# Ordering of the Pool-queue DMAs that build the first weight sum in `s_one`

A Trainium2 kernel in raw Bass, reviewed for correctness before it was run.

## The reference

~~~python
import jax, jax.numpy as jnp
from jax import lax
import numpy as np
D_MODEL = 2048
BATCH = 1
SEQ = 512
DEPTH = 1
DEC_BATCH = 8
DEC_SEQ = 1
PAST_LEN = 2048
PAGE_SIZE = 128
N_HEADS = 16
N_KV_HEADS = 2
HEAD_DIM = 64
GROUP = N_HEADS // N_KV_HEADS
ATTN_WIDTH = N_HEADS * HEAD_DIM
KV_WIDTH = N_KV_HEADS * HEAD_DIM
WINDOW = 128
BLOCK = WINDOW
ROPE_THETA = 10000.0
CONV_WIDTH = D_MODEL // 2
CONV_K = 3
D_FF = 5632
PLE_DIM = 256
RMS_EPS = 1e-6
IN_COLS = ATTN_WIDTH + 2 * KV_WIDTH + 3 * CONV_WIDTH + 2 * D_MODEL
kernel_name = "hybrid_swa_sink_shortconv_convffn_step"
def rmsnorm(x, g):
    xf = x.astype(jnp.float32)
    y = xf * lax.rsqrt(jnp.mean(xf * xf, axis=-1, keepdims=True) + RMS_EPS)
    return (y * g.astype(jnp.float32)).astype(x.dtype)
def rope(x, pos):
    half = HEAD_DIM // 2
    inv = ROPE_THETA ** (-jnp.arange(half, dtype=jnp.float32) / half)
    ang = pos.astype(jnp.float32)[:, None] * inv[None, :]
    cos = jnp.cos(ang)[None, :, None, :]
    sin = jnp.sin(ang)[None, :, None, :]
    xf = x.astype(jnp.float32)
    x1, x2 = xf[..., :half], xf[..., half:]
    return jnp.concatenate([x1 * cos - x2 * sin, x2 * cos + x1 * sin], axis=-1).astype(x.dtype)
def causal_dwconv(u, prev, w):
    full = jnp.concatenate([prev.astype(u.dtype), u], axis=1)
    T = u.shape[1]
    out = w[0] * full[:, 0:T]
    for k in range(1, CONV_K):
        out = out + w[k] * full[:, k:k + T]
    return out, full[:, -(CONV_K - 1):]
def sink_attention(q, k, v, mask, sinks):
    scale = HEAD_DIM ** -0.5
    s = jnp.einsum('nbqkgd,nbckd->nbkgqc', q, k).astype(jnp.float32) * scale
    s = jnp.where(mask[None, :, None, None], s, -jnp.inf)
    sink = sinks.astype(jnp.float32).reshape(N_KV_HEADS, GROUP)[None, None, :, :, None, None]
    sink = jnp.broadcast_to(sink, s.shape[:-1] + (1,))
    pr = jax.nn.softmax(jnp.concatenate([s, sink], axis=-1), axis=-1)[..., :-1]
    return jnp.einsum('nbkgqc,nbckd->nbqkgd', pr.astype(v.dtype), v)
def window_attention_prompt(q, k, v, sinks):
    N, T = q.shape[:2]
    nb = T // BLOCK
    qb = q.reshape(N, nb, BLOCK, N_KV_HEADS, GROUP, HEAD_DIM)
    kb = k.reshape(N, nb, BLOCK, N_KV_HEADS, HEAD_DIM)
    vb = v.reshape(N, nb, BLOCK, N_KV_HEADS, HEAD_DIM)
    def with_prev(xb):
        prev = jnp.pad(xb[:, :-1], ((0, 0), (1, 0), (0, 0), (0, 0), (0, 0)))
        return jnp.concatenate([prev, xb], axis=2)
    qi = jnp.arange(BLOCK)[:, None]
    ci = jnp.arange(2 * BLOCK)[None, :]
    rel = BLOCK + qi - ci
    band = (rel >= 0) & (rel < WINDOW)
    blk = jnp.arange(nb)[:, None, None]
    mask = band[None] & ((blk > 0) | (ci >= BLOCK)[None])
    o = sink_attention(qb, with_prev(kb), with_prev(vb), mask, sinks)
    return o.reshape(N, T, ATTN_WIDTH)
def window_attention_sample(q, k, v, buf_k, buf_v, sinks):
    N, T = q.shape[:2]
    kf = jnp.concatenate([buf_k.astype(k.dtype), k], axis=1)
    vf = jnp.concatenate([buf_v.astype(v.dtype), v], axis=1)
    qpos = PAST_LEN + jnp.arange(T)
    kpos = PAST_LEN - WINDOW + jnp.arange(WINDOW + T)
    rel = qpos[:, None] - kpos[None, :]
    mask = ((rel >= 0) & (rel < WINDOW))[None]
    o = sink_attention(q.reshape(N, 1, T, N_KV_HEADS, GROUP, HEAD_DIM), kf[:, None], vf[:, None], mask, sinks)
    return o.reshape(N, T, ATTN_WIDTH), kf[:, -WINDOW:], vf[:, -WINDOW:]
def layer(x, p, pos, prev_k, prev_v, prev_conv, prev_ffn, w, prompt):
    (g_mix_pre, g_mix_post, g_ffn_pre, g_ffn_post, w_in, sinks, conv_w, w_attn_branch,
     w_conv_branch, b_gate, w_o, w_ffn_up, ffn_conv_w, ffn_conv_b, w_ffn_down, w_ple, w_ple_gate) = w
    N, T = x.shape[:2]
    h = rmsnorm(x, g_mix_pre)
    proj = h @ w_in
    splits = [ATTN_WIDTH, ATTN_WIDTH + KV_WIDTH, ATTN_WIDTH + 2 * KV_WIDTH,
              ATTN_WIDTH + 2 * KV_WIDTH + CONV_WIDTH, ATTN_WIDTH + 2 * KV_WIDTH + 2 * CONV_WIDTH,
              ATTN_WIDTH + 2 * KV_WIDTH + 3 * CONV_WIDTH, ATTN_WIDTH + 2 * KV_WIDTH + 3 * CONV_WIDTH + D_MODEL]
    q, k, v, cb, cc, cu, ga, gb = jnp.split(proj, splits, axis=-1)
    q = rope(q.reshape(N, T, N_HEADS, HEAD_DIM), pos)
    k = rope(k.reshape(N, T, N_KV_HEADS, HEAD_DIM), pos)
    v = v.reshape(N, T, N_KV_HEADS, HEAD_DIM)
    if prompt:
        a = window_attention_prompt(q, k, v, sinks)
        new_k, new_v = k[:, -WINDOW:], v[:, -WINDOW:]
        prev_conv = jnp.zeros((N, CONV_K - 1, CONV_WIDTH), x.dtype)
        prev_ffn = jnp.zeros((N, CONV_K - 1, D_FF), x.dtype)
    else:
        a, new_k, new_v = window_attention_sample(q, k, v, prev_k, prev_v, sinks)
    conv_out, new_conv = causal_dwconv(cc * cu, prev_conv, conv_w)
    b_out = cb * conv_out
    branch_a = a @ w_attn_branch
    branch_b = b_out @ w_conv_branch
    merged = jax.nn.sigmoid(ga + b_gate[0]) * branch_a + jax.nn.sigmoid(gb + b_gate[1]) * branch_b
    x = x + rmsnorm(merged @ w_o, g_mix_post)
    h2 = rmsnorm(x, g_ffn_pre)
    up, gt = jnp.split(h2 @ w_ffn_up, 2, axis=-1)
    uc, new_ffn = causal_dwconv(up, prev_ffn, ffn_conv_w)
    f = (jax.nn.gelu(uc + ffn_conv_b, approximate=True) * gt) @ w_ffn_down
    x = x + rmsnorm(f, g_ffn_post)
    x = x + jax.nn.sigmoid(x @ w_ple_gate) * (p @ w_ple)
    return x, new_k, new_v, new_conv, new_ffn
def setup_inputs(seed: int = 0) -> dict:
    key = jax.random.key(seed)
    ks = jax.random.split(key, 26)
    f32 = jnp.float32
    def nrm(k, shape, scale=1.0):
        return jax.random.normal(k, shape, f32) * scale
    def gain(k):
        return 1.0 + 0.05 * jax.random.normal(k, (DEPTH, D_MODEL), f32)
    return {
        "x_prompt": nrm(ks[0], (BATCH, SEQ, D_MODEL)),
        "x_sample": nrm(ks[1], (DEC_BATCH, DEC_SEQ, D_MODEL)),
        "state_attn_k": nrm(ks[2], (DEPTH, DEC_BATCH, WINDOW, N_KV_HEADS, HEAD_DIM)),
        "state_attn_v": nrm(ks[3], (DEPTH, DEC_BATCH, WINDOW, N_KV_HEADS, HEAD_DIM)),
        "state_conv": nrm(ks[4], (DEPTH, DEC_BATCH, CONV_K - 1, CONV_WIDTH)),
        "state_ffn_conv": nrm(ks[5], (DEPTH, DEC_BATCH, CONV_K - 1, D_FF)),
        "p_prompt": nrm(ks[6], (DEPTH, BATCH, SEQ, PLE_DIM)),
        "p_sample": nrm(ks[7], (DEPTH, DEC_BATCH, DEC_SEQ, PLE_DIM)),
        "norm_mix_pre": gain(ks[8]),
        "norm_mix_post": gain(ks[9]),
        "norm_ffn_pre": gain(ks[10]),
        "norm_ffn_post": gain(ks[11]),
        "w_in": nrm(ks[12], (DEPTH, D_MODEL, IN_COLS), D_MODEL ** -0.5),
        "attn_sinks": nrm(ks[13], (DEPTH, N_HEADS), 0.5),
        "conv_w": nrm(ks[14], (DEPTH, CONV_K, CONV_WIDTH), CONV_K ** -0.5),
        "w_attn_branch": nrm(ks[15], (DEPTH, ATTN_WIDTH, D_MODEL), ATTN_WIDTH ** -0.5),
        "w_conv_branch": nrm(ks[16], (DEPTH, CONV_WIDTH, D_MODEL), CONV_WIDTH ** -0.5),
        "b_gate": nrm(ks[17], (DEPTH, 2, D_MODEL), 0.02),
        "w_o": nrm(ks[18], (DEPTH, D_MODEL, D_MODEL), D_MODEL ** -0.5),
        "w_ffn_up": nrm(ks[19], (DEPTH, D_MODEL, 2 * D_FF), D_MODEL ** -0.5),
        "ffn_conv_w": nrm(ks[20], (DEPTH, CONV_K, D_FF), CONV_K ** -0.5),
        "ffn_conv_b": nrm(ks[21], (DEPTH, D_FF), 0.02),
        "w_ffn_down": nrm(ks[22], (DEPTH, D_FF, D_MODEL), D_FF ** -0.5),
        "w_ple": nrm(ks[23], (DEPTH, PLE_DIM, D_MODEL), PLE_DIM ** -0.5),
        "w_ple_gate": nrm(ks[24], (DEPTH, D_MODEL, D_MODEL), D_MODEL ** -0.5),
    }
def reference(x_prompt, x_sample, state_attn_k, state_attn_v, state_conv, state_ffn_conv,
              p_prompt, p_sample, norm_mix_pre, norm_mix_post, norm_ffn_pre, norm_ffn_post,
              w_in, attn_sinks, conv_w, w_attn_branch, w_conv_branch, b_gate, w_o,
              w_ffn_up, ffn_conv_w, ffn_conv_b, w_ffn_down, w_ple, w_ple_gate):
    pos_prompt = jnp.arange(SEQ, dtype=jnp.int32)
    pos_sample = PAST_LEN + jnp.arange(DEC_SEQ, dtype=jnp.int32)
    xp, xs = x_prompt, x_sample
    kp_l, vp_l, cp_l, fp_l = [], [], [], []
    ks_l, vs_l, cs_l, fs_l = [], [], [], []
    for i in range(DEPTH):
        w = (norm_mix_pre[i], norm_mix_post[i], norm_ffn_pre[i], norm_ffn_post[i], w_in[i],
             attn_sinks[i], conv_w[i], w_attn_branch[i], w_conv_branch[i], b_gate[i], w_o[i],
             w_ffn_up[i], ffn_conv_w[i], ffn_conv_b[i], w_ffn_down[i], w_ple[i], w_ple_gate[i])
        xp, kp, vp, cp, fp = layer(xp, p_prompt[i], pos_prompt, None, None, None, None, w, True)
        xs, kss, vss, css, fss = layer(xs, p_sample[i], pos_sample, state_attn_k[i], state_attn_v[i],
                                       state_conv[i], state_ffn_conv[i], w, False)
        kp_l.append(kp); vp_l.append(vp); cp_l.append(cp); fp_l.append(fp)
        ks_l.append(kss); vs_l.append(vss); cs_l.append(css); fs_l.append(fss)
    new_k_p = jnp.stack(kp_l, 0)
    new_v_p = jnp.stack(vp_l, 0)
    new_c_p = jnp.stack(cp_l, 0)
    new_f_p = jnp.stack(fp_l, 0)
    new_k_s = jnp.stack(ks_l, 0)
    new_v_s = jnp.stack(vs_l, 0)
    new_c_s = jnp.stack(cs_l, 0)
    new_f_s = jnp.stack(fs_l, 0)
    return (xp, xs, new_k_p, new_v_p, new_c_p, new_f_p, new_k_s, new_v_s, new_c_s, new_f_s)
_drawn_inputs = setup_inputs
def setup_inputs(seed=0):
    import zlib
    import numpy as np
    out = dict(_drawn_inputs(seed))
    spreads = {}
    factors = {'attn_sinks': 8.0, 'b_gate': 8.0, 'ffn_conv_b': 5.062}
    for name, (base, spread) in spreads.items():
        noise = np.random.default_rng([zlib.crc32(name.encode()), seed]).standard_normal(out[name].shape)
        drawn = base * np.exp(spread * noise) if base else spread * noise
        out[name] = __import__('jax').numpy.asarray(drawn.astype(out[name].dtype))
    for name, factor in factors.items():
        out[name] = (out[name] * factor).astype(out[name].dtype)
    return out
~~~

## The kernel before

This version failed with a data race:

~~~text
RaceCondition: Single-core race (core 0)
WRITE(s_one_57) without proper synchronization with prior op READ(s_one_57) which is Activation instruction #852, but this WRITE is only synchronized with Activation instructions through #850. The current op is SDMA packets on SWDGE queue 0 (qPoolDynamic) engines 0,1,2,3,4,5,6,7,8,9,10,11,12,13,14,15 (#44 on engine 0).
Prior Instruction I-15254 : ACT Activation wait:S[s1_dma]>=32 out=[dt.float32r@v_hi_58_set+1536:[[2048, 128], [1, 512]]] in=[dt.float32@s_one_57_set+512:[[1024, 128], [1, 512]], 0, 1, 0] func=ActivationFunctionType.Copy  update:S[v_hi_rdy]++1
Current Instruction I-28624 :  PL DMACopy wait:S[s2_done]>=68 out=[dt.float32@s_one_57_set:[[1024, 128], [1, 1024]]] in=[dt.float32@in_sstream_set+23330816:[[1024, 128], [1, 1024]]] queue=qPoolDynamic mode=Copy oob_is_err=True cce_op=AluOpType.bypass single_packet=False ant_dge_precooked=False  update:S[s1_load]+=16
~~~

Parts that the change does not touch are left out, as marked.

~~~python
from contextlib import ExitStack
import concourse.bass as bass
from concourse import mybir
import numpy as np
P = 128
D = 2048
KD = D // P
TP, TS = 512, 8
T = TP + TS
HALF = T // 2
HD, NH, NKV, GRP = 64, 16, 2, 8
KA = NH * HD // P
FF = 5632
KF = FF // P
PLE = 256
KP = PLE // P
BLK = 128
NB = TP // BLK
EPS = 1e-6
SCALE = HD ** -0.5
KH = 8
U_Q, U_CONV, U_SIG = 2, 6, 18
U_O, N_O = 32, KD // 2
U_UP = U_O + KD // 2
U_DOWN = U_UP + KF
DOWN_NK = (8, 8, 6)
U_GATE = U_DOWN + 8 * 3
U_END = U_GATE + KD // 2
SETS = ((0, U_O, 8), (U_O, 8, 8), (U_UP, KF, 8),
        (U_DOWN, 8, 8), (U_DOWN + 8, 8, 8), (U_DOWN + 16, 8, 6), (U_GATE, 8, 8))
NBR = 2 * KD
PLAIN = (0, U_UP, U_GATE)
BR_H = 14 * U_O
PLE_H = 14 * U_UP + 2 * NBR
NPH = 8
R_BR = U_O + 1
R_PLE = R_BR + NBR // 4 + KD // 2
NR = R_PLE + 1 + U_END - U_UP
# ... lines 39 to 42 left out
ATT = {U_CONV + 7: 0, U_CONV + 10: 1, **{U_SIG + n: n + 2 for n in range(14)}}
LAST = max(ATT)
TURN = {u + 1: n for u, n in ATT.items() if u != LAST}
STORING = [u for u in range(U_O) if kind(u) in "qgB"]
# ... lines 47 to 54 left out
C_MIXPRE, C_MIXPOST, C_FFNPRE, C_FFNPOST = 0, KD, 2 * KD, 3 * KD
C_CONVW = 4 * KD
C_BGATE = C_CONVW + 3 * KA
C_FCONVW = C_BGATE + 2 * KD
C_FCONVB = C_FCONVW + 3 * KF
NCHAN = C_FCONVB + KF
def build(nc, sstream, x_in, p_in, chan_in, sinkp_in, sinks_in, cstate_in, fstate_in,
# ... lines 62 to 64 left out
    ALU, ACT, AX = mybir.AluOpType, mybir.ActivationFunctionType, mybir.AxisListType
    with ExitStack() as ctx:
# ... lines 67 to 74 left out
        XB = T * 4
        HB = KH * HALF * 4
# ... lines 77 to 95 left out
        SLOTS = ("11", "12", "21", "A", "E", "4", "6")
# ... lines 97 to 132 left out
        SR = 3 * 32 + GRP
# ... lines 134 to 188 left out
        def scratch(name, shape):
            return nc.dram_tensor(name, shape, f32, kind="Internal").ap()
# ... lines 191 to 198 left out
        pair = [ctx.enter_context(nc.psum_tensor(f"pair{i}", [P, 2, 512], f32)) for i in range(4)]
# ... lines 200 to 214 left out
        def earlier(u, s=None):
            return sum(p <= (u if s is None else SETS[s][0]) for p in PLAIN)
        def in_fp32(u, j):
            return is_first(u) or is_second(u)
        def low_order(s):
            return (0, 3, 1, 5, 2, 4, 6) if s == len(SETS) - 1 else (0, 1, 2, 3, 4, 5, 6)
        def summed(u):
            return sum(w not in PLAIN for w in range(U_O + 1, u + 1))
        def sum_ready_1(eng, u, h):
            if u > U_O:
# ... lines 225 to 227 left out
        def split_of(units):
            return [(u, j, h) for u in units for j in range(7) if not in_fp32(u, j) for h in range(2)]
        SPLIT = split_of(range(U_O))
        BR_S = len(SPLIT)
        SPLIT += [("br", m, h) for m in range(NBR) for h in range(2)]
        SPLIT += split_of(range(U_O, U_UP))
        PLE_S = len(SPLIT)
        SPLIT += [("ple", i, 0) for i in range(NPH)]
        SPLIT += split_of(range(U_UP, U_END))
        place = {x: n for n, x in enumerate(SPLIT)}
        def s_of(u, j, h=0):
            return place[u, j, h]
        def used_by(n):
# ... lines 241 to 260 left out
        HOLDS = [("11", "12", t2, "21", "4", b22, "6")
                 for t2, b22 in (("E", "A"), ("E", "A"), ("E", "A"), ("A", "E"), ("E", "A"),
                                 ("A", "E"), ("A", "E"))]
        S_GATE = len(SETS) - 1
# ... lines 265 to 276 left out
        def slot_free(eng, s, j):
            if s == 1:
                eng.wait_ge(v_used, BR_H + 2 * NBR)
            elif s:
                before = HOLDS[s - 1].index(HOLDS[s][j])
                eng.wait_ge(v_used, h_of(SETS[s][0] - 1, before, 1) + 1)
        def sem(name):
            return ctx.enter_context(nc.semaphore(name))
# ... lines 285 to 287 left out
        X_PARTS = ((0, 1), (1, 2), (2, 4), (4, 6), (6, 8), (8, 10), (10, 12), (12, 14), (14, 16))
# ... lines 289 to 356 left out
        v_hi_rdy = sem("v_hi_rdy")
        v_lo_rdy = sem("v_lo_rdy")
        v_used = sem("v_used")
        t1_done = sem("t1_done")
# ... lines 361 to 401 left out
        def _(sp):
            def load(r, parts=(2, 0, 1, 3)):
                nk = DOWN_NK[2] if r_of(U_DOWN + 16) <= r < r_of(U_GATE) else KH
                for q in parts:
                    if r - 2 == 0:
                        sp.wait_ge(kv_used, (8, 16, 8, 16)[q])
                    elif R_BR <= r - 2 < R_BR + NBR // 4:
                        sp.wait_ge(v_lo_rdy, s_of("br", 4 * (r - 2 - R_BR) + q, 1) + 1)
                    elif r - 2 == R_PLE:
                        sp.wait_ge(v_lo_rdy, PLE_S + 2 * q + 2)
                    elif r >= 2:
                        w, j = unit_of(r - 2), (5, 5, 4, 6)[q]
                        if w in PLAIN:
                            sp.wait_ge(v_used, h_of(w, 0) + (6, 14, 6, 14)[q])
                        elif in_fp32(w, j):
                            sp.wait_ge(v_used, h_of(w, j, 1) + 1)
                        else:
                            sp.wait_ge(v_lo_rdy, s_of(w, j, 1) + 1)
                    sp.dma_start(s_raw[r % 2][q][:, 0:nk * P], sstream[r, q, :, 0:nk * P])\
                      .then_inc(s_rdy[r % 2][q], 16)
# ... lines 422 to 424 left out
            for i, (a, b) in enumerate(X_PARTS):
                sp.dma_start(x_raw[:, a:b, :], x_in[:, a:b, :]).then_inc(x_part[i], 16)
                for q in (a // KH, 2 + a // KH):
                    if i == 0:
                        kv_piece(q, 0, 2, kv_first)
                    elif i > 1:
                        kv_piece(q, a, b, s_rdy[0][q] if b % KH == 0 else x_part[i])
            load(1, (0, 2, 3, 1))
# ... lines 433 to 441 left out
            def h_store(u):
                if u < 0 or kind(u) in "Cu":
                    return
                if kind(u) == "q":
                    sp.wait_ge(rope_done, 2 * (u - U_Q) + 2)
                    dram = q_scr[:, 2 * (u - U_Q):2 * (u - U_Q) + 2, :]
                elif kind(u) == "B":
                    m = (u - U_CONV) // 3
                    sp.wait_ge(b_rdy, 2 * m + 2)
# ... lines 451 to 491 left out
            PIECES = (("11", 0, 0), ("12", 0, 1), ("21", 1, 0), ("22", 1, 1))
# ... lines 493 to 618 left out
        def _(pe):
# ... lines 620 to 749 left out
            def banks_free(s, u, j, parity):
                copies = 1 - earlier(u, s)
                if j == 0 and not (isinstance(u, int) and u < 2):
                    pe.wait_ge(c21_out, u - 1)
                if j == 1 and not (isinstance(u, int) and u == 0):
                    pe.wait_ge(c12_out, u)
                if j == 2:
                    pe.wait_ge(r1_out, u + copies)
                if j == 3 and not (isinstance(u, int) and u == 0):
                    pe.wait_ge(c11_out, u)
                if j == 4:
# ... lines 761 to 763 left out
                if j == 6:
                    pe.wait_ge(c22_out, u + 1)
                if isinstance(u, int) and u - 1 in PLAIN and j in (0, 3):
                    pe.wait_ge(c11_out if j == 0 else c22_out, u)
            def plain_unit(s):
# ... lines 769 to 789 left out
            def raw_product(s, u, j, parity):
# ... lines 791 to 793 left out
                if True:
# ... lines 795 to 797 left out
                    for h in range(2):
                        if j in (0, 3, 6):
                            pe.wait_ge(s_rdy[r % 2][{0: 0, 3: 1, 6: 3}[j]], need)
                        elif j == 1:
                            sum_ready_1(pe, u, h)
                        else:
                            pe.wait_ge({2: s2_done, 4: s3_done, 5: s4_done}[j],
                                       2 * (u - earlier(u)) + h + 1)
                        if j in (1, 2, 4, 6):
                            pe.wait_ge({1: t1_done, 2: t2_done, 4: t3_done, 6: t4_done}[j],
                                       2 * s + h + 1)
                        elif 3 <= s <= 5:
                            pe.wait_ge(f_in[{0: 0, 3: 2, 5: 3}[j]], 16 * (s - 2))
                        w = w_src(u, j, h)
# ... lines 812 to 819 left out
            def first_unit(s):
                if SETS[s][0] in PLAIN:
                    plain_unit(s)
                    return
# ... lines 824 to 828 left out
            def unit(s, u, parity, also={}):
                u0, _, nk = SETS[s]
                kh = nk // 2
                late = s_of(u0 + 2, 0) - 14 * (u0 + 2)
                if -1 in also:
                    also[-1]()
                for j in range(7):
# ... lines 836 to 838 left out
                    for h in range(2):
                        pe.wait_ge(o_rdy, 14 * s + 2 * low_order(s).index(j) + h + 1)
                        pe.wait_ge(v_lo_rdy, 14 * u + (2 * j + h + late + 1))
                        slot = (14 * parity + 2 * j + h + late) % 4
                        for kk in range(kh):
# ... lines 844 to 865 left out
            def ple_tile(t):
# ... lines 867 to 877 left out
                if t % 2 == 0:
                    pe.wait_ge(v_lo_rdy, PLE_S + i + 1)
                for kk in range(KP):
                    w = slice((2 * (t % 2) + kk) * P, (2 * (t % 2) + kk + 1) * P)
# ... lines 882 to 891 left out
            def branch_step(m, p, n):
                if isinstance(m, int) and m == 0:
                    pe.wait_ge(m_ready, 16)
                elif isinstance(m, int) and m == 1:
                    pe.wait_ge(a_rdy, 16)
                else:
# ... lines 898 to 900 left out
                for h in range(2):
                    pe.wait_ge(v_lo_rdy, 2 * m + (BR_S + h + 1))
                    slot = (BR_S + 2 * p + h) % 4
                    for kk in range(4):
# ... lines 905 to 950 left out
        def _(act):
# ... lines 952 to 975 left out
            def v_high(n):
# ... lines 977 to 982 left out
                if j == 1 and u != "br" and u != "ple":
                    sum_ready_1(act, u, h)
                elif q is None:
                    act.wait_ge({2: s2_done, 4: s3_done, 5: s4_done}[j], 2 * (u - earlier(u)) + h + 1)
                else:
# ... lines 988 to 991 left out
            def o_high(s, j):
                u0 = SETS[s][0]
                if s == 1 and j <= 4:
                    act.wait_ge(v_used, BR_H + (NBR if j < 4 else 2 * NBR))
                elif s == 2 and j == 0:
                    act.wait_ge(v_used, PLE_H + NPH)
                elif s:
                    act.wait_ge(v_used, h_of(u0 - 1, j, 1) + 1)
                if s == 2 and 1 <= j <= 4:
# ... lines 1001 to 1005 left out
                for h in range(2):
                    if j in (1, 2, 4, 6):
                        act.wait_ge({1: t1_done, 2: t2_done, 4: t3_done, 6: t4_done}[j], 2 * s + h + 1)
                    elif 3 <= s <= 5:
                        act.wait_ge(f_in[{0: 0, 3: 2, 5: 3}[j]], 16 * (s - 2))
                    else:
# ... lines 1012 to 1033 left out
            def plain_unit(s, d11, d12, d22, d21):
# ... lines 1035 to 1038 left out
                for dst, (a, b), done in ((d11, (0, 1), c11_out), (d12, (1, 1), c12_out),
                                          (d22, (1, 0), c22_out), (d21, (0, 0), c21_out)):
                    if dst is not None:
                        nc.scalar.activation(dst, pair[a][:, b, 0:HALF], ACT.Copy).then_inc(done, 1)
            def second_unit(s, evac):
                u = SETS[s][0] + 1
                nxt = s_of(u + 1, 0)
                for i in range(14):
                    evac(u, i)
                    if u - 1 in PLAIN and i == 1:
                        o_high(s, 5)
                    if u - 1 in PLAIN and u < U_GATE and i == 3:
                        o_high(s, 6)
                    if 8 <= i < 12:
                        v_high(nxt + i - 8)
            def unit(u, evac, ahead=14):
                n = s_of(u, 0)
                for i in range(14):
                    if (u, i // 2, i % 2) in place and s_of(u, i // 2, i % 2) + 4 < n + ahead:
                        v_high(s_of(u, i // 2, i % 2) + 4)
                    evac(u, i)
                    if u == U_GATE + 2 and i == 2:
                        o_high(S_GATE, 6)
            def by(s, evac, first=None, last=14):
                u0, n, _ = SETS[s]
                if u0 not in PLAIN:
                    first_unit(s, first or evac)
                second_unit(s, evac)
# ... lines 1067 to 1080 left out
            def y_evac(squares, copies):
                def evac(u, i):
# ... lines 1083 to 1092 left out
                    if squares:
                        if i == 9:
                            y_square(u, 0)
                        if i == 11:
                            y_square(u, 1)
                        if i == 0 and not is_first(u):
                            y_square(u - 1, 2)
                        if i == 2 and not is_first(u):
                            y_square(u - 1, 3)
                return evac
# ... lines 1103 to 1345 left out
        def _(dve):
# ... lines 1347 to 1530 left out
            def v_low(n):
# ... lines 1532 to 1540 left out
                else:
                    ins = dve.tensor_tensor(v_lo[:, n % 4, 0:width], src, high, ALU.subtract)
                ins.then_inc(v_lo_rdy, 1)
            def quarter(u, q, h):
                n = nk_of(u) // 2 * P
# ... lines 1546 to 1549 left out
            def s1(u, h):
# ... lines 1551 to 1553 left out
                if u:
                    last = h if nk_of(u) == nk_of(u - 1) else 1
                    if is_second(u - 1) or is_first(u - 1) and u - 1 not in PLAIN:
                        dve.wait_ge(v_used, h_of(u - 1, 1, last) + 1)
                    if u - 1 not in PLAIN:
                        dve.wait_ge(s2_done, 2 * (u - 1 - earlier(u - 1)) + last + 1)
                if u > U_O:
# ... lines 1561 to 1619 left out
            def o_low(s, j):
                if s == S_GATE and j == 5:
                    slot_free(dve, s, 5)
                for h in range(2):
                    if s < S_GATE or j not in (0, 3, 5):
                        dve.wait_ge(v_used, h_of(SETS[s][0] + 1, j, h) + 1)
                    dve.wait_ge(o_hi_rdy, 14 * s + 2 * j + h + 1)
# ... lines 1627 to 1666 left out
            def second_unit(s, evac):
                u = SETS[s][0] + 1
                nxt = s_of(u + 1, 0)
                lows = {1: 3, 3: 1, 4: 5, 5: 2, 9: 4} if s == S_GATE else {2 * j + 1: j for j in range(6)}
                for i in range(14):
# ... lines 1672 to 1688 left out
            def unit(u, evac, last):
                n = s_of(u, 0)
                ahead = 16 if u == U_O - 1 else 14 if last and u != U_UP - 1 else 18
                adds = set_of(u) in (4, 5)
                first = (1, 3, 5, 9) if adds else (9,)
                for i in range(14):
                    if i in first:
                        evac(u, i)
                    if (u, i // 2, i % 2) in place and s_of(u, i // 2, i % 2) + 4 < n + ahead:
                        v_low(s_of(u, i // 2, i % 2) + 4)
                    if is_second(u - 1) and i == (5 if u > U_GATE else 1):
                        o_low(set_of(u), 6)
                    if i in (4, 5):
                        s4(u, i - 4)
                    if i in (8, 9) and u != U_O - 1 and u + 1 not in PLAIN:
                        s1(u + 1, i - 8)
                    if i in (10, 11) and u != U_O - 1 and u + 1 not in PLAIN:
                        s3(u + 1, i - 10)
                    if i in (12, 13) and not last:
                        s2(u + 1, i - 12)
                    if i not in first:
                        evac(u, i)
            def by(s, evac, first=None):
                u0, n, _ = SETS[s]
                if u0 in PLAIN:
                    plain_unit(s)
                else:
# ... lines 1716 to 1741 left out
            def y_evac(adds, squares=False):
                def evac(u, i):
# ... lines 1744 to 1756 left out
                    if squares:
                        if i == 2 and not is_first(u):
                            add_square(u - 1, 2)
                        if i == 4 and not is_first(u):
                            add_square(u - 1, 3)
                        if i == 11:
# ... lines 1763 to 1879 left out
                if m == KD + KH + 1:
                    dve.wait_ge(merged_ready, KH)
                    both_halves(t1, 1)
                if m == NBR - 2:
                    both_halves(s1, U_O)
                    both_halves(s3, U_O)
            dve.wait_ge(merged_ready, KD)
            def wo_evac(u, i):
                y_evac(False, True)(u, i)
                if u == U_UP - 1 and i == 9:
                    p_low()
            by(1, wo_evac)
            add_square(U_UP - 1, 2)
            add_square(U_UP - 1, 3)
            def new_x(gain, turn, after={}):
                def product(k):
                    dve.scalar_tensor_tensor(out=y_sb[:, k, :], in0=y_sb[:, k, :],
                                             scalar=chan[:, gain + k:gain + k + 1], in1=rstd[:, :],
                                             op0=ALU.mult, op1=ALU.mult).then_inc(xu_rdy, 1)
                def add(k):
                    dve.wait_ge(xu_rdy, KD * turn + k + 1)
                    dve.tensor_tensor(two(y_sb[:, k, :]), two(y_sb[:, k, :]), x_tile(k), ALU.add)\
                       .then_inc(xn_rdy, 1)
                for t in range(4):
                    dve.wait_ge(x_ld[t], 16 * turn + 16)
                product(0)
                for k in range(1, KD):
                    product(k)
                    add(k - 1)
                    if k in after:
                        after[k]()
                add(KD - 1)
            v_low(PLE_S + 4)
            invert(1)
            v_low(PLE_S + 5)
            dve.wait_ge(rstd_ready, 2)
            new_x(C_MIXPOST, 0, {3: lambda: v_low(PLE_S + 6), 10: lambda: v_low(PLE_S + 7)})
            invert(2)
            dve.wait_ge(rstd_ready, 3)
            def h2(k):
                dve.wait_ge(xn_rdy, k + 1)
                dve.scalar_tensor_tensor(out=x_tile(k), in0=two(y_sb[:, k, :]),
                                         scalar=chan[:, C_FFNPRE + k:C_FFNPRE + k + 1],
                                         in1=two(rstd[:, :]), op0=ALU.mult, op1=ALU.mult)\
                   .then_inc(h2_rdy, 1)
            for k in range(KD):
                h2(k)
            dve.wait_ge(h2_rdy, KD)
            def conv(t, step):
                z = fzb[t % 2]
                def w(n):
                    c = C_FCONVW + n * KF + t
                    return chan[:, c:c + 1]
                if step == 0:
                    dve.wait_ge(c11_out, U_UP + t + 1)
                    dve.wait_ge(c12_out, U_UP + t + 1)
                    if t:
                        dve.wait_ge(gelu_ready, t)
                    dve.scalar_tensor_tensor(out=fcv[:, TP:T], in0=z[:, TP + 2:T + 2], scalar=w(2),
                                             in1=fs_s[:, t, :], op0=ALU.mult, op1=ALU.add)\
                       .then_inc(conv_step, 1)
                    dve.tensor_copy(ftail[:, t, :], z[:, TP:T + 2])
                if step == 1:
                    dve.wait_ge(conv_tap, t + 1)
                    dve.scalar_tensor_tensor(out=fcv[:, 0:TP], in0=z[:, 1:TP + 1], scalar=w(1),
                                             in1=fcv[:, 0:TP], op0=ALU.mult, op1=ALU.add)\
                       .then_inc(conv_step, 1)
                if step == 2:
                    dve.wait_ge(conv_step, 2 * t + 2)
                    dve.scalar_tensor_tensor(out=fcv[:, 0:TP], in0=z[:, 2:TP + 2], scalar=w(2),
                                             in1=fcv[:, 0:TP], op0=ALU.mult, op1=ALU.add)\
                       .then_inc(fconv_ready, 1)
            def f_out(t):
                u = U_UP + t
                produced(u, 6)
                dve.wait_ge(gelu_ready, t + 1)
                if t >= 2:
                    dve.wait_ge(f_stored[t % 2], 32 * (t // 2))
                dve.tensor_tensor(fo[t % 2][:, 0:HALF], ge[:, 0:HALF], x_bank(u), ALU.mult)\
                   .then_inc(c21_out, 1)
                dve.wait_ge(c22_out, u + 1)
                dve.tensor_tensor(fo[t % 2][:, HALF:T], ge[:, HALF:T], g_half[t % 2][:, :], ALU.mult)\
                   .then_inc(f_ready, 1)
            def up_evac(u, i):
                t = u - U_UP
                z = fzb[u % 2]
                late = 7 if t == 1 else 0
                if t and late <= i <= late + 2:
                    conv(t - 1, i - late)
                if t and i == (11 if t == 1 else 6):
                    f_out(t - 1)
                sums(u, i, z[:, 2:2 + HALF], z[:, 2 + HALF:2 + T], g_half[u % 2][:, :])
            dve.wait_ge(pool_set, 6)
            by(2, up_evac)
            def first_down(u, i):
                if u == U_DOWN and i <= 2:
                    conv(KF - 1, i)
                if u == U_DOWN and i == 5:
                    f_out(KF - 1)
                y_evac(False)(u, i)
            by(3, first_down)
            by(4, y_evac(True))
            by(5, y_evac(True, True))
            add_square(U_GATE - 1, 2)
            add_square(U_GATE - 1, 3)
            invert(3)
            dve.wait_ge(rstd_ready, 4)
            new_x(C_FFNPOST, 1)
            dve.wait_ge(xn_rdy, 2 * KD)
            def d_of(u):
                return d_first if u == U_GATE else d_sb[u % 2]
            def gate_mul(u, n):
                i = u - U_GATE
                d, pl = d_of(u), pl_sb[u % 2] if i else pl_first
                dve.wait_ge(sig_ready, 2 * i + n + 1)
                dve.wait_ge(pl_in[i % 2], 16 * (i // 2 + 1))
                dve.tensor_tensor(d[:, n, :], d[:, n, :], pl[:, n, :], ALU.mult).then_inc(gated, 1)
            def gate_add(u, n):
                i = u - U_GATE
                d = d_of(u)
                if i:
                    dve.wait_ge(xx_in[i % 2], 16 * ((i + 1) // 2))
                xx = xx_sb[u % 2][:, n, :] if i else y_sb[:, n, :]
                dve.wait_ge(gated, 2 * i + n + 1)
                dve.tensor_tensor(d[:, n, :], d[:, n, :], xx, ALU.add).then_inc(x_out, 1)
            def gate_evac(u, i):
                d = d_of(u)
                if u > U_GATE:
                    muls, adds = ((6, 7), (10, 11)) if u == U_GATE + 1 else ((1, 2), (3, 6))
                    if i in muls:
                        gate_mul(u - 1, muls.index(i))
                    if i in adds:
                        gate_add(u - 1, adds.index(i))
                sums(u, i, d[:, 0, 0:HALF], d[:, 0, HALF:T], d[:, 1, HALF:T])
                if i == 13:
                    produced(u, 6)
                    dve.tensor_copy(d[:, 1, 0:HALF], x_bank(u)).then_inc(c21_out, 1)
            by(S_GATE, gate_evac)
            for n in range(2):
                gate_mul(U_END - 1, n)
                gate_add(U_END - 1, n)
        @block.gpsimd
        def _(pool):
            pool.memset(ones[:, :], 1.0).then_inc(pool_set, 1)
            pool.memset(kT_sb[:, 0:BLK], 0.0).then_inc(pool_set, 1)
            pool.memset(v_tok[:, 0, :], 0.0).then_inc(pool_set, 1)
            pool.wait_ge(h_rdy, KD)
            pool.wait_ge(kv_out, 2)
            pool.memset(sq_acc[:, :, :], 0.0).then_inc(sq_h_added, 1)
            pool.dma_start(vT_out, vT_sb[:, TP - BLK:T]).then_inc(tail_out, 16)
            pool.wait_ge(rope_done, KA + 1)
            pool.dma_start(kT_out, kT_sb[:, TP:BLK + T]).then_inc(tail_out, 16)
            pool.dma_start(k_cache[:, :, 1:BLK], kcache_in).then_inc(kc_in, 16)
            pool.wait_ge(v_stored, 2)
            pool.wait_ge(state_done, 2)
            pool.wait_ge(tail_out, 32)
            pool.dma_start(v_cache[1:BLK, :, :], vcache_in).then_inc(kc_in, 16)
            pool.dma_start(v_cache[0:1, :, :], v_new[:, :]).then_inc(kc_in, 16)
            pool.memset(ss_sb[:, :, :], 0.0).then_inc(pool_set, 1)
            pool.wait_ge(as_rdy, 1)
            pool.dma_start(a_scr[:, :, TP:T], as_st[:, :, :]).then_inc(as_stored, 16)
            def mask_load(i):
                pool.dma_start(mask_blk[:, :], mask_in[i, :, :]).then_inc(mask_ready[i], 16)
            def q_load(n):
                blk, w = n // 4, n % 4
                pool.dma_start(q_blk[n % 2][:, :, :],
                               q_scr[:, 2 * w:2 * w + 2, blk * BLK:(blk + 1) * BLK])\
                    .then_inc(q_in[n % 2], 16)
            for i in range(2):
                pool.wait_ge(h_stored[i], 16 * stores_before(U_CONV + i))
            mask_load(0)
            q_load(0)
            q_load(1)
            for n in range(16):
                if n + 2 < 16:
                    pool.wait_ge(sc_ready, 2 * n + 2)
                    q_load(n + 2)
                if n == 3:
                    pool.wait_ge(m_ready, 4)
                    mask_load(1)
                pool.wait_ge(a_rdy, n + 1)
                blk, w = n // 4, n % 4
                pool.dma_start(a_scr[:, 2 * w:2 * w + 2, blk * BLK:(blk + 1) * BLK],
                               a_st[n % 2][:, :, :]).then_inc(a_stored[n % 2], 16)
            def add_first_sum(u):
                if u in PLAIN:
                    return
                n = nk_of(u) * P
                if is_second(u - 1) or is_first(u - 1) and u - 1 not in PLAIN:
                    pool.wait_ge(v_used, h_of(u - 1, 1, 1) + 1)
                if u - 1 not in PLAIN:
                    pool.wait_ge(s2_done, 2 * (u - 1 - earlier(u - 1)) + 2)
                pool.dma_start(s_one[:, 0:n], sstream[r_of(u), 2, :, 0:n]).then_inc(s1_load, 16)
                pool.wait_ge(s1_load, 16 * summed(u))
                pool.dma_start(s_one[:, 0:n], sstream[r_of(u), 3, :, 0:n], accum_op=ALU.add).then_inc(s1_dma, 16)
            for u in range(U_O + 1, U_UP):
                add_first_sum(u)
            pool.wait_ge(h2_rdy, KD)
            for c in (2, 3):
                pool.wait_ge(x_stored[c], 16)
            for z in fzb:
                pool.memset(z[:, 0:2], 0.0).then_inc(pool_set, 1)
            pool.memset(sq_acc[:, :, :], 0.0).then_inc(sq_h_added, 1)
            for u in range(U_UP, U_END):
                add_first_sum(u)
def kernel(**inputs):
    import concourse.bacc as bacc
    from concourse.bass_utils import run_bass_kernel_spmd
    v = {n: np.asarray(a) for n, a in inputs.items()}
    f = np.float32
    pairs = np.concatenate([np.r_[HD * t:HD * t + HD, HD * (t + GRP):HD * (t + GRP) + HD]
                            for t in range(GRP)])
    w_in, up, down = v["w_in"][0], v["w_ffn_up"][0], v["w_ffn_down"][0]
    qw, kvw = w_in[:, 0:NH * HD], w_in[:, NH * HD:NH * HD + 2 * P]
    c0 = NH * HD + 2 * P
    cw = KA * P
    def quads(w1, w2, k1, k2):
        nk, nt = len(k1), w1.shape[1] // P
        out = np.zeros((nt, 4, P, KH * P), f)
        for n, (w, k) in enumerate(((w1, k1), (w1, k2), (w2, k1), (w2, k2))):
            rows = np.concatenate([w[P * b:P * b + P] for b in k])
            out[:, n, :, :nk * P] = (rows.reshape(nk, P, nt, P).transpose(2, 1, 0, 3)
                                     .reshape(nt, P, nk * P))
        return out
    def tiles(w, odd):
        return w.reshape(w.shape[0], -1, 2, P)[:, :, odd].reshape(w.shape[0], -1)
    def branch(w):
        return w.reshape(KA, P, KD, P).transpose(2, 1, 0, 3).reshape(KD // 4, 4, P, KH * P)
    lower, upper = range(KH), range(KH, 2 * KH)
    def pairs_of(w):
        return quads(tiles(w, 0), tiles(w, 1), lower, upper)
    wp = v["w_ple"][0]
    ple = wp.reshape(KP, P, 4, 4, P).transpose(2, 1, 3, 0, 4).reshape(1, 4, P, KH * P)
    g0 = c0 + 3 * cw
    gates = quads(w_in[:, g0:g0 + D], w_in[:, g0 + D:g0 + 2 * D], lower, upper)
    conv = np.stack([pairs_of(w_in[:, c0 + o:c0 + o + cw]) for o in (cw, 2 * cw, 0)], 1)
    sparts = [quads(kvw[:, 0:P], kvw[:, P:2 * P], lower, upper), gates[0:U_Q], pairs_of(qw[:, pairs]),
              conv.reshape(-1, 4, P, KH * P), gates[U_Q:],
              branch(v["w_conv_branch"][0]), branch(v["w_attn_branch"][0][pairs]),
              pairs_of(v["w_o"][0]), ple, quads(up[:, :FF], up[:, FF:], lower, upper)]
    for c, nk in enumerate(DOWN_NK):
        sparts.append(quads(tiles(down, 0), tiles(down, 1), range(16 * c, 16 * c + nk),
                            range(16 * c + nk, 16 * c + 2 * nk)))
    sparts.append(pairs_of(v["w_ple_gate"][0]))
    sstream = np.concatenate(sparts)
    def fmajor(a):
        return a.T.reshape(a.shape[1] // P, P, a.shape[0]).transpose(1, 0, 2)
    def cols(a):
        return a.reshape(a.shape[0], -1, P).transpose(2, 0, 1).reshape(P, -1)
    x = fmajor(np.concatenate([v["x_prompt"][0], v["x_sample"][:, 0]]))
    p = fmajor(np.concatenate([v["p_prompt"][0, 0], v["p_sample"][0, :, 0]]))
    chan = np.concatenate([cols(v["norm_mix_pre"]), cols(v["norm_mix_post"]),
                           cols(v["norm_ffn_pre"]), cols(v["norm_ffn_post"]),
                           cols(v["conv_w"][0]), cols(v["b_gate"][0]),
                           cols(v["ffn_conv_w"][0]), cols(v["ffn_conv_b"])], 1)
    sk = v["attn_sinks"][0].reshape(NKV, 4, 2)
    sinkp = np.broadcast_to(sk.transpose(1, 0, 2).reshape(1, NH), (P, NH))
    sinks = np.zeros((P, 1), f)
    for quadrant in range(4):
        g0 = GRP * (quadrant // 2)
        sinks[32 * quadrant:32 * quadrant + GRP, 0] = v["attn_sinks"][0][g0:g0 + GRP]
    def state(a, k):
        return a.reshape(TS, 2, k, P).transpose(3, 2, 0, 1)
    ks = v["state_attn_k"][0].reshape(TS, BLK, P)
    vs = v["state_attn_v"][0].reshape(TS, BLK, P)
    eye = np.eye(P, dtype=f)
    rot = np.zeros((P, P), f)
    for h in range(2):
        for d in range(HD // 2):
            rot[HD * h + HD // 2 + d, HD * h + d] = -1.0
            rot[HD * h + d, HD * h + HD // 2 + d] = 1.0
    inv = (f(10000.0) ** (-np.arange(HD // 2, dtype=f) / f(HD // 2))).astype(f)
    pos = np.concatenate([np.arange(TP), np.full(TS, 2048)]).astype(f)
    ang = (pos[None, :] * inv[:, None]).astype(f)
    rots = np.stack([np.tile(np.cos(ang), (4, 1)), np.tile(np.sin(ang), (4, 1))]).astype(f)
    qi, ci = np.arange(BLK)[:, None], np.arange(2 * BLK)[None, :]
    rel = BLK + qi - ci
    band = (rel >= 0) & (rel < BLK)
    mask = np.stack([np.where(band & ((b > 0) | (ci >= BLK)), 0.0, -1e30) for b in range(NB)])
    feeds = dict(
        sstream=sstream, x=x, p=p, chan=chan, sinkp=sinkp, sinks=sinks,
        cstate=state(v["state_conv"][0], KA), fstate=state(v["state_ffn_conv"][0], KF),
        kcache=ks[:, 1:].transpose(2, 0, 1), vcache=vs[:, 1:].transpose(1, 0, 2),
        kstate=ks[:, 1:], vstate=vs[:, 1:],
        cst1=v["state_conv"][0][:, 1], fst1=v["state_ffn_conv"][0][:, 1],
        mats=np.stack([eye, rot]), rots=rots, mask=mask.astype(f))
    outs = dict(y=(KD, P, T), kT=(P, BLK + TS), vT=(P, BLK + TS), ctail=(P, KA, TS + 2),
                ftail=(P, KF, TS + 2), kold=(TS, BLK - 1, P), vold=(TS, BLK - 1, P),
                cold=(TS, KA * P), fold=(TS, FF))
    nc = bacc.Bacc("TRN2", target_bir_lowering=False, num_devices=1)
    arrays, args = {}, []
    for name, a in feeds.items():
        arrays[f"in_{name}"] = np.ascontiguousarray(a)
        args.append(nc.dram_tensor(f"in_{name}", list(a.shape), mybir.dt.from_np(a.dtype),
                                   kind="ExternalInput").ap())
    for name, shape in outs.items():
        args.append(nc.dram_tensor(f"out_{name}", list(shape), mybir.dt.float32,
                                   kind="ExternalOutput").ap())
    build(nc, *args)
    r = run_bass_kernel_spmd(nc, [arrays], core_ids=[0]).results[0]
    g = {n: np.asarray(r[f"out_{n}"]) for n in outs}
    def tmajor(a):
        return a.transpose(2, 1, 0).reshape(a.shape[2], -1)
    y = g["y"].reshape(D, T).T
    kt, vt = g["kT"].T, g["vT"].T
    ct, ft = tmajor(g["ctail"]), tmajor(g["ftail"])
    def new_state(old, new):
        return np.concatenate([old, new], 1)
    kn, vn = (new_state(o, t[BLK:, None]).reshape(1, TS, BLK, NKV, HD)
              for o, t in ((g["kold"], kt), (g["vold"], vt)))
    cn, fn = (new_state(o[:, None], t[2:, None])[None] for o, t in ((g["cold"], ct), (g["fold"], ft)))
    c = np.ascontiguousarray
    return (c(y[:TP])[None], c(y[TP:])[:, None],
            c(kt[:BLK]).reshape(1, 1, BLK, NKV, HD), c(vt[:BLK]).reshape(1, 1, BLK, NKV, HD),
            c(ct[:2])[None, None], c(ft[:2])[None, None], kn, vn, cn, fn)
~~~

## The change

For units after `U_O`, the first weight sum is built on the Pool queue. One DMA loads a quarter of the stream into `s_one`, and a second adds the other quarter with `accum_op=ALU.add`, so the Vector engine is spared the addition. The change makes the load for unit `u` also wait until the low-order split of unit `u - 1` has consumed its sum. Since that split follows the high-order copy on the Scalar engine, one `v_lo_rdy` wait is meant to release both readers of `s_one` before it is overwritten.

~~~diff
--- before.py
+++ after.py
@@ -2066,8 +2066,10 @@
                     return
                 n = nk_of(u) * P
                 if is_second(u - 1) or is_first(u - 1) and u - 1 not in PLAIN:
                     pool.wait_ge(v_used, h_of(u - 1, 1, 1) + 1)
+                elif u - 1 not in PLAIN:
+                    pool.wait_ge(v_lo_rdy, s_of(u - 1, 1, 1) + 1)
                 if u - 1 not in PLAIN:
                     pool.wait_ge(s2_done, 2 * (u - 1 - earlier(u - 1)) + 2)
                 pool.dma_start(s_one[:, 0:n], sstream[r_of(u), 2, :, 0:n]).then_inc(s1_load, 16)
                 pool.wait_ge(s1_load, 16 * summed(u))
~~~

## The check

The check is the build for the chip, then a run in the instruction-level simulator with its race detector on. The run must end, and the outputs must be finite and agree with the reference within bounds. The ways it can end:

A. it passes
B. a data race: two accesses to the same memory (SBUF, PSUM or DRAM) that nothing orders, a PSUM bank conflict among them
C. a semaphore race: a wait that different increments can meet, or an increment or clear that is not ordered with a wait and can change what the wait sees
D. deadlock or hang: instructions wait on each other for ever, whether the build finds the cycle, the simulator stops, or the run times out
E. NaN or inf turns up in an output or on the way
F. wrong values: finite, but they differ from the reference by more than the check allows
G. a read of memory that was never written or still holds another tile's data, or an access out of bounds
H. the build refuses the kernel: no space, an operand or instruction that the hardware rules do not allow, or a check of the builder such as low-precision accumulation
I. the chip stops the program with an error

## The review, before the run

**Readers of `s_one`.** In first and second units the PE reads the sum directly as fp32, and `v_used` covers that. In split units three instructions read it: `v_high(u,1,h)` on ACT, `v_low(u,1,h)` on DVE, and `s2` on DVE. The reported race was at u = 35. There `s2_done>=68` is 2·(34−1)+2, so u−1 = 34 is the first split unit, and the ACT copy of (34,1,1) was uncovered.

**The new wait at u = 35.** `pool.wait_ge(v_lo_rdy, s_of(u - 1, 1, 1) + 1)` means DVE has finished `v_low(34,1,1)`. That instruction subtracts `high`, so it must follow the ACT copy that increments `v_hi_rdy`; its own wait is in the omitted lines. `v_lo_rdy` has one incrementing engine and entries are issued in `place` order, so the count is unambiguous. Both split readers are covered, and `s2_done` covers `s2`. The key exists because only first and second units are missing from `place`.

**Deadlock.** In `unit(u-2)` at i = 13, DVE issues `v_low(s_of(u-2,6,1)+4)`, which is (u−1,1,1). It issues `s2(u-1,1)` in that same trip. The sum for u is first needed in `unit(u-1)` at i = 12. Pool is therefore released before DVE or ACT can block on `s1_dma`. After a second unit, the next four splits are prepared inside `second_unit`, again before the following sum is needed. No cycle found.

**Counts.** `s1_load` waits for `16 * summed(u)`. `summed` skips PLAIN units, and `add_first_sum` returns on them, so the totals agree. The accumulate follows completion of its own load.

**Set boundaries.**
- u = 33, 34: u−1 is a first non-plain or a second unit, so `v_used` and `s2_done` apply. Safe.
- u = 84, 92, 100: u−1 is split, so the new wait applies. Safe.
- u = 85, 93, 101: u−1 is first and not plain, so `v_used` applies. Safe.
- u = 41 (`U_UP + 1`): u−1 = 40 is in PLAIN, so none of the waits before the load in `add_first_sum` run. However, `pool.wait_ge(h2_rdy, KD)` stands before the second loop. DVE issues `h2` after `by(1, wo_evac)`, so all uses of the sum of unit 39 are behind it. Safe.
- u = 109 (`U_GATE + 1`): `U_GATE` = 84 + 24 = 108 is in PLAIN. Unit 108 is neither second nor a non-plain first, the `elif` tests `u - 1 not in PLAIN`, and the `s2_done` wait has the same test. All three are skipped, and nothing like `h2_rdy` stands between 107 and 109 in `for u in range(U_UP, U_END)`.

**Working out u = 109.** For u = 107, Pool waits for `s2_done` ≥ 210 and the split of 106. It loads, waits for `s1_load` ≥ 1184, and issues the accumulate into `s_one`. The call for 108 returns. The call for 109 then at once issues `pool.dma_start(s_one[:, 0:n], sstream[r_of(u), 2, ...])`.

The accumulate for 107 may still be in flight. The Trainium skill's page "DMA: Bandwidth & Descriptors" says that sharing a queue does not order two such writes. Even if the detector treats them as ordered, the readers of unit 107 are unprotected. `v_high(107,1,h)`, `v_low(107,1,h)` and `s2(107,h)` need only the accumulate for 107, and neither the load for 109 nor these reads wait for the other. The Pool queue does not order them.

The missing conditions are `v_lo_rdy >= s_of(107,1,1)+1` and `s2_done >= 212`. This boundary deserves the least trust.

**Other items.** For nk = 6 the slice is 768 columns on load and accumulate alike. `s_raw` reuse is not touched by the change. Issuing the accumulate from Pool suits SWDGE. Numerics are one fp32 addition.

Chances: A 4%, B 90%, C 1%, D 2%, E 0.5%, F 1.5%, G 0.5%, H 0.5%, I 0%.
Forecast: B

## The result

The version failed with a data race.

~~~text
RaceCondition: Single-core race (core 0)
WRITE(s_one_57) without proper synchronization with prior op WRITE(s_one_57) that updates s1_dma to 1184, but this WRITE only waited on s1_dma >= 1168. Both are SDMA packets (numbered per (queue, engine) ring, over the whole run, in the order their producers registered them): prior is packets on SWDGE queue 0 (qPoolDynamic) engines 0,1,2,3,4,5,6,7,8,9,10,11,12,13,14,15 (#187 on engine 0); current is packets on SWDGE queue 0 (qPoolDynamic) engines 0,1,2,3,4,5,6,7,8,9,10,11,12,13,14,15 (#188 on engine 0): same ring (engine 0), but no packet from #187 up to (not including) #188 carries DMB or WB, [cut]
Prior Instruction I-28986 :  PL DMACopy wait:S[s1_load]>=1184 out=[dt.float32@s_one_57_set:[[1024, 128], [1, 768]]] in=[dt.float32@in_sstream_set+61734912:[[1024, 128], [1, 768]]] queue=qPoolDynamic mode=Copy oob_is_err=True cce_op=AluOpType.add single_packet=False ant_dge_precooked=False  update:S[s1_dma]+=16
Current Instruction I-28987 :  PL DMACopy out=[dt.float32@s_one_57_set:[[1024, 128], [1, 1024]]] in=[dt.float32@in_sstream_set+62652416:[[1024, 128], [1, 1024]]] queue=qPoolDynamic mode=Copy oob_is_err=True cce_op=AluOpType.bypass single_packet=False ant_dge_precooked=False  update:S[s1_load]+=16
~~~

## The repair

A later version passed the same check. Against the failing version:

~~~diff
--- before.py
+++ after.py
@@ -2059,24 +2059,26 @@
                     mask_load(1)
                 pool.wait_ge(a_rdy, n + 1)
                 blk, w = n // 4, n % 4
                 pool.dma_start(a_scr[:, 2 * w:2 * w + 2, blk * BLK:(blk + 1) * BLK],
                                a_st[n % 2][:, :, :]).then_inc(a_stored[n % 2], 16)
             def add_first_sum(u):
                 if u in PLAIN:
                     return
                 n = nk_of(u) * P
-                if is_second(u - 1) or is_first(u - 1) and u - 1 not in PLAIN:
-                    pool.wait_ge(v_used, h_of(u - 1, 1, 1) + 1)
-                elif u - 1 not in PLAIN:
-                    pool.wait_ge(v_lo_rdy, s_of(u - 1, 1, 1) + 1)
-                if u - 1 not in PLAIN:
-                    pool.wait_ge(s2_done, 2 * (u - 1 - earlier(u - 1)) + 2)
+                w = u - 2 if u - 1 in PLAIN else u - 1
+                if in_fp32(w, 1):
+                    pool.wait_ge(v_used, h_of(w, 1, 1) + 1)
+                else:
+                    pool.wait_ge(v_lo_rdy, s_of(w, 1, 1) + 1)
+                pool.wait_ge(s2_done, 2 * (w - earlier(w)) + 2)
+                if u > U_O + 1:
+                    pool.wait_ge(s1_dma, 16 * summed(u - 1))
                 pool.dma_start(s_one[:, 0:n], sstream[r_of(u), 2, :, 0:n]).then_inc(s1_load, 16)
                 pool.wait_ge(s1_load, 16 * summed(u))
                 pool.dma_start(s_one[:, 0:n], sstream[r_of(u), 3, :, 0:n], accum_op=ALU.add).then_inc(s1_dma, 16)
             for u in range(U_O + 1, U_UP):
                 add_first_sum(u)
             pool.wait_ge(h2_rdy, KD)
             for c in (2, 3):
                 pool.wait_ge(x_stored[c], 16)
             for z in fzb:
~~~

## Why

**The fault.** In `add_first_sum(u)` every wait that protects the old contents of `s_one` is conditional on unit `u - 1`. The `if` and the new `elif` exclude a unit in `PLAIN`, and `if u - 1 not in PLAIN:` guards the `s2_done` wait. But a plain unit has no first sum: the function returns at `if u in PLAIN:`. After a plain unit, the last contents of `s_one` therefore belong to `u - 2`, and nothing waits for them.

**Where it bites.** `U_UP` is 40, `U_DOWN` is 84, `U_GATE` is 108, so `PLAIN` is (0, 40, 108). Two calls follow a plain unit: u = 41 and u = 109. Before u = 41 stands `pool.wait_ge(h2_rdy, KD)`, which comes after all of `by(1, wo_evac)` on the Vector engine. Before u = 109 there is nothing, because the loop `for u in range(U_UP, U_END)` runs straight from 107 through 108 to 109.

**The message, counted out.**
- `summed(107)` is 7 (units 33 to 39) plus 67 (units 41 to 107), which is 74, and 16 · 74 = 1184. The prior write waits for `S[s1_load]>=1184` and raises `s1_dma` to 1184. Its 768 columns match nk = 6 in the last down set. It is the accumulate of unit 107.
- The current write has no wait, and 1024 columns. Its stream offset lies 62652416 − 61734912 = 917504 elements later. One row of the stream is 4 · 128 · 1024 = 524288 elements and one quarter is 131072. From quarter 3 of one row to quarter 2 two rows on is 1048576 − 131072 = 917504. It is the load of unit 109.
- "Only waited on s1_dma >= 1168" is 16 · 73, the accumulate of unit 106. Pool has no `s1_dma` wait of its own here, so it learned that value indirectly. The `s2_done` wait of u = 107 (2 · (106 − 2) + 2 = 210) and the split wait on 106 are the evident route.

The accumulate and the following load thus sit back to back on one ring, and the tool finds no barrier between them. The `elif` itself did its work: the earlier race at unit 35, against the ACT copy of unit 34, is no longer reported. The gap at u = 109 is older than the change: the `PLAIN` tests on the `v_used` and `s2_done` waits stand in the version before as well, whose reported race came earlier, at unit 35. The change left the gap open.

**The repair.** `w = u - 2 if u - 1 in PLAIN else u - 1` names the unit that last filled `s_one`. The waits are then made for `w` without any exemption. At u = 109, w is 107, and Pool waits for `v_lo_rdy` at `s_of(107, 1, 1) + 1` and `s2_done` at 2 · (107 − 2) + 2 = 212. These protect the readers of the old sum. `pool.wait_ge(s1_dma, 16 * summed(u - 1))` gives 1184 at u = 109 and orders the two writes directly.

This is a cure, since each wait is for a real completion. The `s1_dma` wait alone would answer the printed message but leave the readers of 107 open. In the other direction, the consumer waits probably order the writes too, as they did for unit 106 in the message. The repair added both, so no run shows whether either alone would pass.

**What changes nothing else.** `if in_fp32(w, 1)` is the old first-or-second test written shorter; for the other units the branch chosen is the same, and from u = 34 on the `s1_dma` wait is added. At u = 41 the new waits (`v_lo_rdy` ≥ `s_of(39, 1, 1) + 1`, `s2_done` ≥ 78, `s1_dma` ≥ 112) repeat what `h2_rdy` already ensured.

## On a chip

Harm is likely on a chip too. The Trainium skill's page "DMA: Bandwidth & Descriptors" says that DMAs on one engine and queue are not ordered in their writes, and that a plain write landing inside an accumulate's read and write-back is lost. By the code, the load of 109 could also replace the sum of 107 before its readers take it, giving wrong finite values without an error; no chip run is shown.

## The review in hindsight

The forecast was right, and so was the place. The deciding step was to list the set boundaries one at a time and ask what each guard does when `u - 1` is in `PLAIN`. That separated u = 41, which `h2_rdy` covers, from u = 109, where "all three are skipped". Of the numbers it gave before the run, `s1_load` ≥ 1184 is printed in the tool's message, and `s2_done` ≥ 210, which the message does not print, fits its `s1_dma` value of 1168; the review also named the write-against-write pair that the tool reported. It also named the missing consumer waits, `v_lo_rdy` for 107 and `s2_done >= 212`, both of which the repair makes. It did not list the explicit `s1_dma` wait that the repair adds, but the conditions it gave would probably imply it, so this is no real flaw.

## What to carry to other kernels

When a buffer's reuse wait is written in terms of "the previous unit", check the units that skip the buffer: the wait must cover the last unit that really filled it, unless another wait already does. List every call that follows a skipped unit and find the line that orders it, because one such call can be covered by an unrelated wait while the next is not. When work moves from an engine's program order to a DMA queue, check that every write over old bytes is ordered by completion waits, direct or implied, after the earlier write and after its readers on the compute engines, since the queue does not order them.
